# A change to a kernel

A Trainium2 kernel in raw Bass. Each change is traced through the code before it is run; then its result is given, and at the end why.

## The inputs

From the reference program:

~~~python
D_MODEL = 1024
BATCH = 1
SEQ = 512
DEPTH = 2
CTX_LEN = 256
GRID_W = 64
HEAD_DIM = 64
N_HEADS = D_MODEL // HEAD_DIM
CONV_CH = D_MODEL // 2
FOURIER_CH = D_MODEL // 2
FOURIER_GROUP = 64
CONV_WIDTH = 3
WIN_ROWS = 8
WIN_COLS = 16
D_FF = 4 * D_MODEL
N_MOD = 6
EPS = 1e-6
N_META = 16
BLOCK = 128
META_PAD = BLOCK - N_META
ROPE_THETA = 10000.0
NORM_EPS = 1e-6
NEG_INF = -1e30
SWA_HEADS = D_MODEL // (2 * HEAD_DIM)
SWA_KV_HEADS = SWA_HEADS // 4
SWA_GROUP = SWA_HEADS // SWA_KV_HEADS
SWA_WINDOW = 128
SWA_WIDTH = SWA_HEADS * HEAD_DIM
SWA_KV_WIDTH = SWA_KV_HEADS * HEAD_DIM
CONV_CHANNELS = D_MODEL // 2
CONV_WIDTH_2 = 31
CONV_LN_EPS = 1e-5
SB_HEADS = D_MODEL // HEAD_DIM
SB_WIDTH = SB_HEADS * HEAD_DIM
AB_SPLITS = (SWA_WIDTH, SWA_KV_WIDTH, SWA_KV_WIDTH, SWA_WIDTH, 2 * CONV_CHANNELS, CONV_CHANNELS)
AB_IN = sum(AB_SPLITS)
AB_MIX = SWA_WIDTH + CONV_CHANNELS
SB_SPLITS = (SB_WIDTH, SB_WIDTH, SB_WIDTH, SB_WIDTH)
SB_IN = sum(SB_SPLITS)
def setup_inputs(seed=0):
    out = dict(first_inputs(seed))
    for name, value in second_inputs(seed + 1).items():
        if name != "x":
            out[name + "_2"] = value
    return out
def setup_inputs(seed=0):
    import zlib
    import numpy as np
    out = dict(_drawn_inputs(seed))
    spreads = {}
    factors = {'norm_mix_g': 3.977,
     'norm_mlp_g': 17.908,
     'na_q_g': 200.0,
     'na_k_g': 200.0,
     'na_rpb': 200.0,
     'ab_sinks_2': 200.0,
     'ab_conv_ln_b_2': 200.0,
     'meta_tokens_2': 5.068,
     'ab_pre_norm_2': 40.083,
     'ab_conv_b_2': 64.0,
     'ab_conv_ln_g_2': 64.0,
     'ab_post_norm_2': 64.0,
     'sb_pre_norm_2': 56.862,
     'sb_post_norm_2': 64.0,
     'ctx': 6.788,
     'c_ctx': 6.223,
     'na_w_qkv': 5.338,
     'na_w_out': 5.375}
    for name, (base, spread) in spreads.items():
        noise = np.random.default_rng([zlib.crc32(name.encode()), seed]).standard_normal(out[name].shape)
        drawn = base * np.exp(spread * noise) if base else spread * noise
        out[name] = __import__('jax').numpy.asarray(drawn.astype(out[name].dtype))
    for name, factor in factors.items():
        out[name] = (out[name] * factor).astype(out[name].dtype)
    return out
~~~

## The kernel

This version passes the check below. Parts that the changes do not touch are left out, as marked.

~~~python
from contextlib import ExitStack
import numpy as np
import concourse.bass as bass
from concourse import mybir
F32 = mybir.dt.float32
F32R = mybir.dt.float32r
ALU = mybir.AluOpType
ACT = mybir.ActivationFunctionType
AX_X = mybir.AxisListType.X
P = 128
D = 1024
KT_D = D // P
# ... lines 13 to 19 left out
GRID_W, GRID_R = 64, NX // 64
# ... lines 21 to 23 left out
HALF = D // 2
# ... lines 25 to 29 left out
TW = 1024
SW = 776
RPB_R, RPB_C = 15, 31
RPB_PAD = 32
WIDE = 48
TILES = []
ADA_FIRST = 16
def ada_quads(c):
    return [3 * (c // 2)] if c % 2 == 0 else [3 * (c // 2) + 1, 3 * (c // 2) + 2]
def ada_after_up(layer, c, i):
# ... lines 40 to 42 left out
    first = i if c else i - 1
    return tiles[2 * first:2 * first + 2] if first >= 0 else []
# ... lines 45 to 70 left out
    for layer in range(2):
# ... lines 72 to 186 left out
            g(("v4", v, t))
    for m in range(KT_D):
        g(("out4", m))
    g(("postc", 1))
    g(("post", 1))
_groups()
GROUP = {key: i for i, key in enumerate(GROUPS)}
SIDE = [(kind, m) for m in range(KT_D) for kind in (("q", "k0", "k1", "g") if m + 1 < KT_D else ("g",))]
SIDE_AT = {key: i for i, key in enumerate(SIDE)}
SIDE_BANK = 3
NH = (NX + NM) // 2
VEC = {}
def _vec():
    at = 0
    for name, n in (("cond", 16), ("adab0", 96), ("adab1", 96), ("gmix0", 16), ("gmix1", 16), ("gmlp0", 16),
                    ("gmlp1", 16), ("conv3", 12), ("qg", 1), ("kg", 1), ("pre3", 8), ("post3", 8), ("pre4", 8),
                    ("post4", 8), ("conv31", 4 * TAPS), ("convb", 4), ("lng", 4), ("lnb", 4), ("sinks", SWA_HEADS)):
        VEC[name] = (at, n)
        at += n
    return at
NVEC = _vec()
CON = {}
# ... lines 209 to 215 stand in the diff
NCON = _con()
NA_BASE = [0, 8, 24, 32]
NA_KIND = [0, 1, 1, 2]
NA_WIDE = [16, 8, 0]
NA_VT = [(0, 1), (6, 7), (7, 8), (2, 3)]
def build(nc, stream, xT, ctxT, metaT, vecs, consts, d64, ropes, rpb, out):
    with ExitStack() as ctx:
        def sb(name, shape, dt=F32, scope=ctx):
            return scope.enter_context(nc.sbuf_tensor(name, shape, dt))
        def sem(name):
            return ctx.enter_context(nc.semaphore(name))
        def sems(name, n):
            return [sem(f"{name}{i}") for i in range(n)]
        XT = sb("XT", [P, KT_D, N1])
        raw = sb("raw", [P, 4, TW])
        WH = sb("WH", [P, 4, TW], F32R)
        WL = sb("WL", [P, 4, TW], F32R)
        S = sb("S", [P, 4 * SW])
        vec = sb("vec", [P, NVEC])
        con = sb("con", [P, NCON])
        mod = [sb(f"mod{i}", [P, 96]) for i in range(2)]
# ... lines 237 to 243 stand in the diff
        S0, S1, S2, S3 = (S[:, i * SW:(i + 1) * SW] for i in range(4))
        def v(name, j=None, n=1):
            at, width = VEC[name]
            return vec[:, at:at + width] if j is None else vec[:, at + j:at + j + n]
        def c_(name):
            at, width = CON[name]
            return con[:, at:at + width]
        with ExitStack() as s:
            HH1 = sb("HH1", [P, KT_D, N1], F32R, s)
            HL1 = sb("HL1", [P, KT_D, N1], F32R, s)
            GH1 = sb("GH1", [P, KT_D, N1], F32R, s)
            with ExitStack() as s2:
                sb("below_rows", [P, 4, N1], F32, s2)
                ada_rows0 = sb("ada_rows0", [P, 4, 512], F32, s2)
            GL1 = sb("GL1", [P, KT_D, N1], F32R, s)
            FT = sb("FT", [P, 4, N1], F32, s)
            D64 = sb("D64", [P, 2 * P], F32, s)
        with ExitStack() as s:
            with ExitStack() as s2:
                QT1 = sb("QT1", [P, KT_D, NX], F32, s2)
            OH2 = sb("OH2", [P, KT_D, NX], F32R, s)
            KT1 = sb("KT1", [P, KT_D, N1], F32, s)
# ... lines 266 to 311 left out
        def pair(g):
            q, kind = g % 4, GROUPS[g][0]
            flat = ps[:, 2 * q:2 * q + 2, :].rearrange("p b n -> p (b n)")
            half2 = kind in ("in3", "rot", "lnsum", "pw", "out3", "k4")
            return flat[:, 512 - N2 // 2:512 + N2 // 2] if half2 else flat
        def ada_rows(layer, s):
            return (ada_rows0[:, s, :], FT[:, s, 0:512])[layer]
# ... lines 319 to 329 left out
        NA_MASKED = [XT[:, :, at:at + 96].rearrange("p r (a c) -> p r a c", a=3) for at in (NX, NX + 96)]
# ... lines 331 to 362 left out
        cond_mul = sem("cond_mul")
        cond_hi = sem("cond_hi")
# ... lines 365 to 459 left out
        def mod_col(layer, sec, j, e):
            at = 2 * (KT_D * sec + j) + e
            return mod[layer][:, at:at + 1]
# ... lines 463 to 498 left out
        def _(sp):
            rows = stream.rearrange("t p n -> (t p) n")
            for slot in range(4):
                sp.dma_start(raw[:, slot, :], stream[slot]).then_inc(raw_loaded[slot], 16)
            def load_tiles(first, last):
                with sp.Fori(first // 4, last // 4) as i:
                    for slot in range(4):
                        sp.wait_ge(lo_done[slot], i)
                        sp.dma_start(raw[:, slot, :], rows[bass.ds(4 * P * i + P * slot, P), :])\
                          .then_inc(raw_loaded[slot], 16)
            def load_bias(h):
                if h >= 2:
                    sp.wait_ge(bias_done, 3 * (h - 1))
                for r in range(8):
                    at = RPB_PAD + h * RPB_R * RPB_C + r * RPB_C - 16
                    src = bass.AP(rpb.tensor, at, [[1, 16], [RPB_C, 8], [1, WIDE]])
# ... lines 515 to 530 left out
            for n in range(NT // 4 * 4, NT):
                sp.wait_ge(lo_done[n % 4], n // 4)
                sp.dma_start(raw[:, n % 4, :], stream[n]).then_inc(raw_loaded[n % 4], 16)
# ... lines 534 to 538 left out
        def _(pool):
            def split(slot, count):
                pool.wait_ge(hi_done[slot], count)
                nc.gpsimd.tensor_tensor(WL[:, slot, :], raw[:, slot, :], WH[:, slot, :].bitcast(F32),
                                        ALU.subtract).then_inc(lo_done[slot], 1)
            first = ADA_FIRST // 4
# ... lines 545 to 549 left out
            def mask_bias(h, kinds):
# ... lines 551 to 553 left out
                mask = c_("namask").rearrange("p (a c) -> p a c", a=3)
                for a in kinds:
                    at = 16 - NA_WIDE[a]
                    nc.gpsimd.tensor_tensor(NA_MASKED[h % 2][:, :, a, :], NA_BIAS[h % 2][:, :, at:at + 32],
                                            mask[:, a:a + 1, :].broadcast_to([P, 8, 32]), ALU.add).then_inc(bias_done, 1)
            def split_tiles(i0, i1):
                with pool.Fori(i0, i1) as i:
                    for slot in range(4):
                        split(slot, i + 1 - first)
            attention = (TILE["out2", 0] + 3) // 4
            split_tiles(first, attention)
            mask_bias(0, range(3))
            for k in range(NS):
# ... lines 567 to 571 left out
                nc.gpsimd.tensor_tensor(p, p, r.broadcast_to([P, 512]), ALU.mult).then_inc(p_norm, 1)
            sinks = (TILE["out3", 0] + 3) // 4
            split_tiles(attention, sinks)
            for k in range(SS):
# ... lines 576 to 580 left out
                nc.gpsimd.tensor_tensor(p, p, r.broadcast_to([q, n]), ALU.mult).then_inc(p_norm, 1)
# ... lines 582 to 585 left out
            for n in range(NT // 4 * 4, NT):
                split(n % 4, n // 4 + 1 - first)
            post_add(1)
        @block.scalar
        def _(act):
            AHEAD = 3
            def upper(n, q=None, st=0, sg=0):
                slot = n % 4
                act.wait_ge(raw_loaded[slot], 16 * turn(n, q, st) + 16)
# ... lines 595 to 599 left out
                        act.wait_ge(dft_used, i + 1)
                    elif kind == "g4" or kind in ("q4", "k4") and i:
                        last = ("g", i) if kind == "g4" else ("q" if kind == "q4" else "k1", i - 1)
                        act.wait_ge(side_full, SIDE_AT[last] + 1)
                    elif kind == "ada" and i % 4 < 3:
                        count = 3 * (i // 4 - 4 if layer == 0 else i // 4 + 8) + i % 4 + 1
                        act.wait_ge(ada_used, count if q is None else count + 9 * q)
                    else:
                        g = last_group(n - 4)
                        act.wait_ge(ps_full[g % 4], turn(g, q, sg) + 1)
                nc.scalar.activation(WH[:, slot, :], raw[:, slot, :], ACT.Copy).then_inc(hi_done[slot], 1)
            def ahead(n, q=None, st=0, sg=0):
                if n + AHEAD < NT:
                    upper(n + AHEAD, q, st, sg)
            def full(g, q=None, sg=0):
                act.wait_ge(ps_full[g % 4], turn(g, q, sg) + 1)
            def free(g, q=None, sg=0):
                act.wait_ge(ps_free[g % 4], turn(g, q, sg) + 1)
            act.dma_start(vec[:], vecs).then_inc(const_in, 16)
            act.dma_start(con[:], consts).then_inc(const_in, 16)
            act.dma_start(D64[:], d64).then_inc(const_in, 16)
            act.dma_start(XT[:, :, 0:NX], xT.rearrange("(j p) n -> p j n", p=P)).then_inc(x_in, 16)
            act.dma_start(XT[:, :, NX:N1], ctxT.rearrange("(j p) n -> p j n", p=P)).then_inc(x_in, 16)
# ... lines 623 to 629 stand in the diff
                    ins = nc.scalar.activation(ROOT[0:rows, a:b], pair(g)[0:rows, a:b], ACT.Sqrt, bias=c_("eps")[0:rows])
                ins.then_inc(ps_free[g % 4], 1)
            def square(r, j):
                n = NORM_N[r]
                wait_x(act, r, j)
                if j >= 3:
                    act.wait_ge(sq_used, 7 * r + j - 2)
                dst = (S0, S1)[j % 2] if j else S2
                nc.scalar.activation(dst[:, 0:n], XT[:, j, 0:n], ACT.Square).then_inc(sq_done, 1)
            def norm(r, squared=0, after_squares=lambda: None):
                n = NORM_N[r]
                hh = NORM_H[r][0]
                for j in range(squared, KT_D):
                    square(r, j)
                after_squares()
                root(GROUP["normc", r], n)
                for j in range(KT_D):
                    act.wait_ge(tn_done, KT_D * r + j + 1)
                    t = (S0, S1)[j % 2]
                    if NORM_MOD[r] is None:
                        nc.scalar.activation(hh[:, j, 0:n], t[:, 0:n], ACT.Copy).then_inc(h_hi, 1)
                        continue
# ... lines 652 to 659 left out
            for i in range(16):
                ahead(TILE["in1", i])
                g = GROUP["in1", i]
                if i < 4:
                    full(g)
                    nc.scalar.activation(FT[:, i, :], pair(g)[:, 0:N1], ACT.Copy).then_inc(ps_free[g % 4], 1)
                elif i % 3 == 1:
# ... lines 667 to 672 left out
                    nc.scalar.activation(S0[:, 0:N1], pair(g)[:, 0:N1], ACT.Copy).then_inc(ps_free[g % 4], 1)
                for quad, kk in ada_after_in1(i):
                    ahead(TILE["ada", 0, 4 * quad + kk])
                if i >= 4 and i % 3 == 0:
                    j = (i - 4) // 3
                    act.wait_ge(ay_done, j + 1)
                    nc.scalar.activation(GH1[:, j, :], S3[:, 0:N1], ACT.Copy).then_inc(mix_hi, 1)
            for t in range(6):
                g = GROUP["dft1", t]
                full(g)
                nc.scalar.activation(HH1[:].rearrange("p j n -> p (j n)")[:, t * TW:(t + 1) * TW], pair(g),
                                     ACT.Copy).then_inc(u_hi, 1)
            for i in range(6):
                ahead(TILE["dft", i])
            for j in range(4):
                g = GROUP["dft2", j]
                full(g)
                nc.scalar.activation(GH1[:, 4 + j, :], pair(g)[:, 0:N1], ACT.Copy).then_inc(mix_hi, 1)
# ... lines 691 to 718 left out
            def qk_root(i):
# ... lines 720 to 722 left out
                nc.scalar.activation(S3[:, 0:n], pair(g)[:, 0:n], ACT.Sqrt, bias=c_("eps")).then_inc(ps_free[g % 4], 1)
            for i in range(16):
# ... lines 725 to 732 left out
                nc.scalar.activation((S0, S1)[i % 2][:, 0:n], pair(g)[:, 0:n], ACT.Copy).then_inc(raw_copied, 1)
# ... lines 734 to 740 left out
            for w in range(4):
                ahead(TILE["v1", 2 * w])
                for t in range(6):
                    g = GROUP["v1", w, t]
                    full(g)
                    nc.scalar.activation(V1[:, t, 256 * w:256 * w + 256], pair(g)[:, 0:256], ACT.Copy)\
                      .then_inc(ps_free[g % 4], 1)
                ahead(TILE["v1", 2 * w + 1])
            def qk_upper(unit, q, k, used):
# ... lines 750 to 752 left out
                nc.scalar.activation(qs[:, unit % 2, 0, :], q, ACT.Copy)
                nc.scalar.activation(ks[:, unit % 2, 0, :], k, ACT.Copy).then_inc(qk_hi, 1)
# ... lines 755 to 763 left out
            def na_pt(k):
# ... lines 765 to 767 left out
                nc.scalar.activation(NA_PT[k % 2][:, 0:512], ps[:, 3 + k % 2, :], ACT.Copy).then_inc(pt_done, 1)
            def na_out(m):
                act.wait_ge(o_full, 8 * m + 8)
                nc.scalar.activation(OH2[:, m, :], ps[:, 5 + m % 2, :], ACT.Copy).then_inc(o_hi, 1)
# ... lines 772 to 799 left out
            def ln_root():
                g = GROUP["lnsum", 1]
                full(g)
                nc.scalar.activation(LN_ROOT, pair(g)[:, 0:N2], ACT.Sqrt, bias=c_("lneps")).then_inc(ps_free[g % 4], 1)
            def ln_silu(j):
# ... lines 805 to 809 left out
                nc.scalar.activation(CH[:, j, :], CV[:, j, :], ACT.Copy).then_inc(c_hi, 1)
            for i in range(22):
# ... lines 812 to 815 left out
                if i in (8, 9, 10, 11, 12, 13):
# ... lines 817 to 821 left out
                    nc.scalar.activation((S0, S1)[i % 2][:, 0:N2], pair(g)[:, 0:N2], ACT.Copy,
                                         scale=HD ** -0.5 if 9 <= i < 13 else 1.0).then_inc(ps_free[g % 4], 1)
                    if i == 12:
                        act.wait_ge(rope_done, 1)
                        nc.scalar.activation(KR[64:128, 1, :], KR[0:64, 0, :], ACT.Copy).then_inc(kr_swapped, 1)
                        nc.scalar.activation(KR[0:64, 1, :], KR[64:128, 0, :], ACT.Copy).then_inc(kr_swapped, 1)
# ... lines 828 to 840 left out
                if i == 14:
                    g = GROUP["v3"]
                    full(g)
                    nc.scalar.activation(V3[:, 0:4, :].rearrange("p t n -> p (t n)"), pair(g)[:, 0:NX], ACT.Copy)
                    nc.scalar.activation(V3[0:NM, 4, :], pair(g)[0:NM, NX:NX + P], ACT.Copy).then_inc(ps_free[g % 4], 1)
# ... lines 846 to 849 left out
            for m in range(4):
                act.wait_ge(ay_done, 4 + m + 1)
                nc.scalar.activation(HH4[:, 4 + m, 0:N2], (S0, S1)[m % 2][:, 0:N2], ACT.Copy).then_inc(mix_hi, 1)
# ... lines 853 to 865 left out
            def swa_pt(k):
# ... lines 867 to 873 left out
                if w:
                    nc.scalar.activation(dst[:, 0:w], bank[:, 0:w], ACT.Copy).then_inc(pt_done, 1)
                nc.scalar.activation(dst[0:NM, w:w + q], bank[0:NM, w:w + q], ACT.Copy).then_inc(pt_done, 1 if w else 2)
            def swa_out(b):
# ... lines 878 to 880 left out
                nc.scalar.activation(HH4[:, 0:4, b * P:b * P + q], go, ACT.Copy).then_inc(o_hi, 1)
# ... lines 882 to 888 left out
            def post(layer):
# ... lines 890 to 892 left out
                for m in range(KT_D):
# ... lines 894 to 896 left out
                    nc.scalar.activation(y[:, m, 0:n], pair(g)[:, 0:n], ACT.Copy).then_inc(ps_free[g % 4], 1)
# ... lines 898 to 910 left out
            nc.scalar.activation(QS4[:, 0, 0, :], pair(GROUP["q4", 0])[:, 0:NX], ACT.Copy, scale=HD ** -0.5).then_inc(qk_hi, 1)
            full(GROUP["k4", 0])
            nc.scalar.activation(KS4[:, 0, 0, :], pair(GROUP["k4", 0]), ACT.Copy).then_inc(qk_hi, 1)
            for w in range(4):
                ahead(TILE["v4", 2 * w])
                for t, rows in token_tiles(N2):
                    g = GROUP["v4", w, t]
                    full(g)
                    nc.scalar.activation(V4[0:rows, t, 256 * w:256 * w + 256], pair(g)[0:rows, 0:256], ACT.Copy)\
# ... lines 920 to 931 left out
            def sb_pt(k):
# ... lines 933 to 937 left out
                nc.scalar.activation(SB_PT[k % 2][:, 0:w], ps[:, 4 + k % 2, 0:w], ACT.Copy).then_inc(pt_done, 1)
                nc.scalar.activation(SB_PT[k % 2][0:NM, w:w + P], sb_meta(k), ACT.Copy).then_inc(pt_done, 1)
            def sb_out(m):
                act.wait_ge(o_gated, 5 + m + 1)
                nc.scalar.activation(OH5[:, m, :], GO4[:], ACT.Copy).then_inc(o_hi, 1)
            def sb_side(k):
# ... lines 944 to 954 left out
                if kind == "g":
                    ins = nc.scalar.activation(GS4[:], ps[:, SIDE_BANK, :], ACT.Sigmoid)
                elif kind == "q":
                    ins = nc.scalar.activation(QS4[:, (m + 1) % 2, 0, :], ps[:, SIDE_BANK, :], ACT.Copy, scale=HD ** -0.5)
                else:
                    at = NH * (kind == "k1")
                    ins = nc.scalar.activation(KS4[:, (m + 1) % 2, 0, at:at + NH], ps[:, SIDE_BANK, 0:NH], ACT.Copy)
                ins.then_inc(side_hi, 1)
            for k in range(NB + 5):
                if k < NB:
                    sb_sig(k)
                if 2 <= k < NB + 2:
                    sb_pt(k - 2)
                if k >= 3 and (k - 3) % 8 == 7:
                    sb_out((k - 3) // 8)
                if k < NB:
                    sb_side(k)
            post(1)
        @block.vector
        def _(dve):
            def full(g, q=None, sg=0):
                dve.wait_ge(ps_full[g % 4], turn(g, q, sg) + 1)
# ... lines 977 to 991 stand in the diff
                if first:
                    nc.vector.sem_inc(lo_done[3], 1)
            def ada_cols(layer, batch, q=None):
                g = GROUP["adat", layer, batch]
                w = 8 * (4 - layer)
                full(g, q, MLP_G[0])
                cols = slice(w * batch, w * batch + w) if q is None else bass.ds(w * batch + w * q, w)
                at, width = VEC[f"adab{layer}"]
                bias, to = vec[:, at:at + width][:, cols], mod[layer][:, cols]
                if layer == 0 and batch == 0:
                    nc.vector.tensor_tensor(to, pair(g)[:, 0:w], bias, ALU.add).then_inc(ps_free[g % 4], 1)
                    return
                both = pair(g)[:, 0:2 * w].rearrange("p (n a e) -> p n a e", a=2, e=2)
                first = ada_sum[:, 0:w].rearrange("p (n e) -> p n e", e=2)
                nc.vector.tensor_tensor(first, both[:, :, 0, :], bias.rearrange("p (n e) -> p n e", e=2), ALU.add)\
                  .then_inc(ada_added, 1)
                count = batch + 2 * layer + layer
                dve.wait_ge(ada_added, count if q is None else count + q)
                nc.vector.tensor_tensor(to.rearrange("p (n e) -> p n e", e=2), first, both[:, :, 1, :], ALU.add)\
                  .then_inc(ps_free[g % 4], 1)
            def norm_sum(r, j):
                n = NORM_N[r]
# ... lines 1014 to 1017 left out
            def rstd(g, n, done):
                free(g)
                for rows, a, b in token_parts(n):
                    ins = nc.vector.reciprocal(RSTD[0:rows, a:b], ROOT[0:rows, a:b])
                ins.then_inc(done, 1)
            def norm(r):
# ... lines 1024 to 1027 left out
                if NORM_MOD[r] is not None:
                    layer, sec = NORM_MOD[r]
                    free(GROUP["adat", layer, {0: 0, 1: 2, 2: 3, 3: 3}[r]])
                    nc.vector.scalar_tensor_tensor(amul[:], mod[layer][:, 16 * (sec + 1):16 * (sec + 2)], 1.0,
                                                   v(NORM_G[r]), ALU.add, ALU.mult).then_inc(amul_done, 1)
# ... lines 1033 to 1051 left out
                for j in range(KT_D):
# ... lines 1053 to 1056 left out
                    if NORM_MOD[r] is None:
                        nc.vector.scalar_tensor_tensor(t[:, 0:n], XT[:, j, 0:n], v(NORM_G[r], j), pair(g)[:, 0:n],
                                                       ALU.mult, ALU.mult).then_inc(tn_done, 1)
                    else:
                        if n > NX:
                            nc.vector.scalar_tensor_tensor(t[:, NX:n], XT[:, j, NX:n], amul[:, 2 * j + 1:2 * j + 2],
                                                           pair(g)[:, NX:n], ALU.mult, ALU.mult)
                        nc.vector.scalar_tensor_tensor(t[:, 0:NX], XT[:, j, 0:NX], amul[:, 2 * j:2 * j + 1],
                                                       pair(g)[:, 0:NX], ALU.mult, ALU.mult).then_inc(tn_done, 1)
# ... lines 1066 to 1070 left out
            def x_update(g, m, layer, sec, n, q=None, sg=0, order=False):
                full(g, q, sg)
                if n > NX:
                    nc.vector.scalar_tensor_tensor(XT[:, m, NX:n], pair(g)[:, NX:n], mod_col(layer, sec, m, 1),
                                                   XT[:, m, NX:n], ALU.mult, ALU.add)
# ... lines 1076 to 1078 left out
                nc.vector.scalar_tensor_tensor(x, y, mod_col(layer, sec, m, 0), x, ALU.mult, ALU.add)\
# ... lines 1080 to 1095 left out
            for at in (0, NX + 1, N1 + 2):
                nc.vector.memset(S1[:, at:at + 1], 0.0).then_inc(zpad_set, 1)
            for i in range(16):
                g = GROUP["in1", i]
                j = (i - 4) // 3
                if i >= 4 and i % 3 == 2:
# ... lines 1102 to 1105 left out
                    nc.vector.tensor_tensor(S1[:, 1:NX + 1], pair(g)[:, 0:NX], S0[:, 0:NX], ALU.mult)
                    nc.vector.tensor_tensor(S1[:, NX + 2:N1 + 2], pair(g)[:, NX:N1], S0[:, NX:N1], ALU.mult)\
# ... lines 1108 to 1112 left out
                    nc.vector.tensor_scalar(S2[:, 0:w], S1[:, 2:w + 2], v("conv3", j), None, ALU.mult)\
                      .then_inc(conv_step, 1)
                    for tap in (1, 2):
                        dve.wait_ge(conv_step, 3 * j + tap)
                        nc.vector.scalar_tensor_tensor(S2[:, 0:w], S1[:, 2 - tap:w + 2 - tap], v("conv3", 4 * tap + j),
                                                       S2[:, 0:w], ALU.mult, ALU.add).then_inc(conv_step, 1)
                if i >= 4 and i % 3 == 0:
# ... lines 1120 to 1123 left out
                    nc.vector.tensor_tensor(S3[:, 0:NX], pair(g)[:, 0:NX], S2[:, 0:NX], ALU.mult)
                    nc.vector.tensor_tensor(S3[:, NX:N1], pair(g)[:, NX:N1], S2[:, NX + 1:N1 + 1], ALU.mult)\
# ... lines 1126 to 1136 left out
            for t in range(6):
# ... lines 1138 to 1141 left out
                at = slice(t * TW, (t + 1) * TW)
                nc.vector.tensor_tensor(HL1[:].rearrange("p j n -> p (j n)")[:, at], pair(g),
                                        HH1[:].rearrange("p j n -> p (j n)")[:, at].bitcast(F32), ALU.subtract)\
# ... lines 1145 to 1152 left out
            def mlp_up(layer, c, q):
                n = MLP_N[layer]
                hh, hl = hid(layer, c)
                for i in range(4):
# ... lines 1157 to 1161 left out
                    nc.vector.tensor_tensor(s, t, t, ALU.mult).then_inc(hid_sq, 1)
# ... lines 1163 to 1180 left out
            def qk_norm(i):
# ... lines 1182 to 1188 left out
                nc.vector.scalar_tensor_tensor(dst, (S0, S1)[i % 2][:, 0:n], qg8[:] if i < 8 else v("kg"), S3[:, 0:n],
                                               ALU.mult, ALU.mult).then_inc(qk_done, 1)
# ... lines 1191 to 1234 left out
            def conv_taps(j, first, last):
                for k in range(first, last):
                    src = U3[:, j, TAPS - 1 - k:TAPS - 1 - k + N2]
                    w = v("conv31", TAPS * j + k)
                    if k == 0:
                        free(GATE_USE[j])
                        dve.wait_ge(pad_set, 1)
                        nc.vector.tensor_scalar(CV[:, j, :], src, w, v("convb", j), ALU.mult, ALU.add)\
                          .then_inc(cv_step, 1)
                    else:
                        dve.wait_ge(cv_step, TAPS * j + k)
                        nc.vector.scalar_tensor_tensor(CV[:, j, :], src, w, CV[:, j, :], ALU.mult, ALU.add)\
                          .then_inc(cv_step, 1)
            def rotate(i):
# ... lines 1249 to 1253 left out
                nc.vector.tensor_tensor(dst, pair(g)[:, 0:N2], rope[:, 1, :], ALU.mult).then_inc(ps_free[g % 4], 1)
                nc.vector.tensor_tensor(t, t, rope[:, 0, :], ALU.mult).then_inc(rope_cos, 1)
# ... lines 1256 to 1258 left out
            def gate(n):
# ... lines 1260 to 1267 left out
                nc.vector.tensor_tensor(dst, pair(g)[:, 0:N2], (S2, S3)[n % 2][:, 0:N2], ALU.mult)\
                  .then_inc(ps_free[g % 4], 1)
            def ln_center():
                g = GROUP["lnsum", 0]
                full(g)
                nc.vector.tensor_scalar(LN_MEAN, pair(g)[:, 0:N2], 1.0, None, ALU.mult).then_inc(ps_free[g % 4], 1)
# ... lines 1274 to 1276 left out
            def ln_scale():
# ... lines 1278 to 1282 left out
                for j in range(4):
                    nc.vector.scalar_tensor_tensor(CV[:, j, :], CV[:, j, :], v("lng", j), LN_RSTD, ALU.mult, ALU.mult)\
                      .then_inc(ln_t, 1)
            def ln_silu(j):
                dve.wait_ge(ln_sig, j + 1)
                nc.vector.scalar_tensor_tensor(CV[:, j, :], CV[:, j, :], v("lnb", j), (S0, S1)[j % 2][:, 0:N2],
                                               ALU.add, ALU.mult).then_inc(ln_c, 1)
# ... lines 1290 to 1312 left out
            for m in range(4):
# ... lines 1314 to 1316 left out
                nc.vector.tensor_tensor(t, pair(g)[:, 0:N2], SGB[:, m, :], ALU.mult).then_inc(ay_done, 1)
# ... lines 1318 to 1322 left out
            def swa_scores(k):
# ... lines 1324 to 1329 left out
                nc.vector.tensor_tensor(s, s, c_("swamask")[0:q, 0:w], ALU.add).then_inc(s_biased, 1)
# ... lines 1331 to 1333 left out
                nc.vector.tensor_scalar(small[0:q, 4 + k % 3:5 + k % 3], small[0:q, k % 2:k % 2 + 1],
                                        v("sinks", h)[0:q], -1.0, ALU.max, ALU.mult).then_inc(nmx_done, 1)
# ... lines 1336 to 1345 left out
            def swa_gate(b):
# ... lines 1347 to 1352 left out
                nc.vector.tensor_tensor(go, o, SGA[:, :, b * P:b * P + q], ALU.mult).then_inc(o_gated, 1)
# ... lines 1354 to 1369 left out
            def post(layer):
# ... lines 1371 to 1379 left out
                for m in range(KT_D):
                    nc.vector.scalar_tensor_tensor(y[:, m, 0:n], y[:, m, 0:n], v(gain, m), pair(g)[:, 0:n], ALU.mult, ALU.mult)\
# ... lines 1382 to 1391 left out
            nc.vector.scalar_tensor_tensor(QS4[:, 0, 1, :], pair(g)[:, 0:NX], HD ** -0.5, QS4[:, 0, 0, :].bitcast(F32),
                                           ALU.mult, ALU.subtract).then_inc(ps_free[g % 4], 1)
# ... lines 1394 to 1399 left out
            def sb_mask(k):
                dve.wait_ge(s_full, NS + SS + k + 1)
                s = sb_scores(k)[:, 0:P]
                nc.vector.tensor_tensor(s, s, c_("sbmask"), ALU.add).then_inc(s_biased, 1)
            def sb_weights(k):
# ... lines 1405 to 1408 left out
                nc.vector.tensor_tensor_scan(SB_CP[:, 1:n + 1], SB_OM[:, 0:n], SB_OM[:, 0:n], 1.0, ALU.mult, ALU.bypass)\
# ... lines 1410 to 1412 left out
                nc.vector.tensor_tensor(a, a, SB_CP[:, 0:n], ALU.mult).then_inc(p_norm, 1)
            def sb_gate(m):
# ... lines 1415 to 1417 left out
                nc.vector.tensor_tensor(GO4[:], ps[:, 6, :], SG4[:], ALU.mult).then_inc(o_gated, 1)
# ... lines 1419 to 1422 left out
            def sb_side(k):
# ... lines 1424 to 1428 left out
                if kind == "g":
                    ins = nc.vector.tensor_tensor(SG4[:], ps[:, SIDE_BANK, :], GS4[:], ALU.mult)
                elif kind == "q":
                    qs = QS4[:, (m + 1) % 2]
                    ins = nc.vector.scalar_tensor_tensor(qs[:, 1, :], ps[:, SIDE_BANK, :], HD ** -0.5, qs[:, 0, :].bitcast(F32),
                                                         ALU.mult, ALU.subtract)
                else:
                    at = NH * (kind == "k1")
                    ks = KS4[:, (m + 1) % 2]
                    ins = nc.vector.tensor_tensor(ks[:, 1, at:at + NH], ps[:, SIDE_BANK, 0:NH],
                                                  ks[:, 0, at:at + NH].bitcast(F32), ALU.subtract)
# ... lines 1440 to 1451 left out
        def _(pe):
# ... lines 1453 to 1457 left out
            def parts(slot, h):
                return ((WH[:, slot, :], h[0]), (WH[:, slot, :], h[1]), (WL[:, slot, :], h[0]))
            def column_parts(n):
                if n == N2:
                    return slice(0, N2 // 2), slice(N2 // 2, N2)
                return (slice(0, NX), slice(NX, n)) if n > NX else (slice(0, n),)
            def project(g, tile, h, n, depth=KT_D, width=P, col=0, ready=None, q=None, st=0, sg=0):
                weights(tile, q, st)
                empty(g, q, sg)
                for k in range(depth):
                    if ready is not None:
                        ready(k)
                    for i, (w, x) in enumerate(parts(tile % 4, h)):
                        lhs = w[:, k * width + col:k * width + col + P]
                        first, last = k == 0 and i == 0, k == depth - 1 and i == 2
                        for cols in column_parts(n):
                            ins = nc.tensor.matmul(pair(g)[:, cols], lhs, x[:, k, cols], start=first, stop=last)
# ... lines 1475 to 1492 left out
                for cols in column_parts(n):
                    ins = nc.tensor.matmul(pair(g)[:, cols], lhs, rhs[:, cols], start=True, stop=True)
                ins.then_inc(ps_full[g % 4], 1)
            def token_rstd(gc, g, n, rstd_ready, count):
                empty(gc)
                for t, w in token_tiles(n):
                    ins = nc.tensor.matmul(pair(gc)[0:w, t:t + 1], S2[:, t * P:t * P + w], c_("mean")[:, 0:1],
                                           start=True, stop=True)
                ins.then_inc(ps_full[gc % 4], 1)
                empty(g)
                pe.wait_ge(rstd_ready, count)
                for t, w in token_tiles(n):
                    ins = nc.tensor.matmul(pair(g)[:, t * P:t * P + w], RSTD[0:w, t:t + 1].broadcast_to([w, P]),
                                           c_("ident")[0:w, 0:w], start=True, stop=True)
                ins.then_inc(ps_full[g % 4], 1)
            def norm(r):
                pe.wait_ge(sq_used, 7 * r + 7)
                token_rstd(GROUP["normc", r], GROUP["norm", r], NORM_N[r], rstd_done, r + 1)
            def ada_first(quad):
                g = GROUP["adaq", 0, quad]
                empty(g)
                for slot in range(4):
# ... lines 1515 to 1522 stand in the diff
                if kk == 0:
                    empty(g, q, MLP_G[0])
                weights(tile, q, MLP_T[0])
                for kb in range(2):
                    for i, w in enumerate((WH, WL)):
                        ins = nc.tensor.matmul(pair(g)[0:4, 0:512], cond4[:, 2 * kk + kb, :],
                                               w[:, tile % 4, 512 * kb:512 * kb + 512],
                                               start=(kk == 0 and kb == 0 and i == 0), stop=(kk == 3 and kb == 1 and i == 1))
                ins.then_inc(ada_used if kk < 3 else ps_full[g % 4], 1)
            def ada_rows_in(layer, batch, q=None):
                g, last = GROUP["adat", layer, batch], GROUP["adaq", layer, (4 - layer) * (batch + 1) - 1]
                if g - last != 4:
                    empty(g, q, MLP_G[0])
# ... lines 1536 to 1547 stand in the diff
                s0 = t0 % 4
                assert s0 % 2 == 0
                for e in range(2):
                    weights(t0 + e)
                for t, rows in token_tiles(n):
                    g = GROUP[kind, w, t]
                    empty(g)
                    for k in range(KT_D):
                        for i, (x, rhs) in enumerate(((h[0], WH), (h[0], WL), (h[1], WH))):
                            nc_last = k == KT_D - 1 and i == 2
                            ins = nc.tensor.matmul(pair(g)[0:rows, 0:256], x[:, k, t * P:t * P + rows],
                                                   rhs[:, s0:s0 + 2, k * P:(k + 1) * P],
# ... lines 1560 to 1566 stand in the diff
            ada_rows_in(0, 0)
            ada_turn(0, 0)
            pe.wait_ge(cond_lo, 1)
            H1 = (HH1, HL1)
            for i in range(16):
                if i == 0:
                    project_two([(GROUP["in1", j], TILE["in1", j], N1) for j in range(2)], H1, 0)
                elif i > 1:
                    project(GROUP["in1", i], TILE["in1", i], H1, N1)
                for quad, kk in ada_after_in1(i):
                    ada_tile(0, quad, kk)
                if i == 8:
                    ada_rows_in(0, 1)
                    ada_turn(0, 1)
            for i in range(4):
                g = GROUP["in1", i]
                pe.wait_ge(ps_free[g % 4], turn(g) + 1)
            for t in range(6):
                g = GROUP["dft1", t]
                empty(g)
                for j in range(4):
                    ins = nc.tensor.matmul(pair(g)[:, 256 * j:256 * j + 256], FT[:, j, t * P:(t + 1) * P], D64[:],
                                           start=True, stop=True)
# ... lines 1590 to 1651 left out
            def qk_sum(i):
                g = GROUP["qk1", i]
                pe.wait_ge(ps_free[g % 4], turn(g) + 1)
                plain(GROUP["qksum", i], c_("headmean"), S2, NX if i < 8 else N1)
# ... lines 1656 to 1669 left out
            def na_s(k):
# ... lines 1671 to 1674 left out
                rows = slice(64 * e, 64 * e + 64)
                at = GRID_R * NA_BASE[t]
                for to, first in ((0, at), (256, NX)):
                    for i, (a, b) in enumerate(QK_PARTS):
                        q, key = QS1[rows, m % 2, a, t * P:(t + 1) * P], KS1[rows, m % 2, b, first:first + 256]
                        ins = nc.tensor.matmul(ps[:, k % 3, to:to + 256], q, key, start=(i == 0), stop=(i == 2))
                ins.then_inc(s_full, 1)
            def na_t(k):
# ... lines 1683 to 1685 left out
                for i in range(4):
                    ins = nc.tensor.transpose(ps[:, 3 + k % 2, i * P:(i + 1) * P], NA_P[k % 3][:, i * P:(i + 1) * P],
                                              c_("ident"))
                ins.then_inc(pt_full, 1)
            def na_pv(k):
# ... lines 1691 to 1696 left out
                cols = slice((2 * m + e) * HD, (2 * m + e + 1) * HD)
# ... lines 1698 to 1719 left out
            def ln_sum(s):
# ... lines 1721 to 1723 left out
                for j in range(4):
# ... lines 1725 to 1728 left out
                    for cols in column_parts(N2):
                        ins = nc.tensor.matmul(pair(g)[:, cols], c_("lnmean"), x[:, cols], start=(j == 0), stop=(j == 3))
# ... lines 1731 to 1733 left out
            for i in range(22):
# ... lines 1735 to 1742 left out
                if i == 14:
# ... lines 1744 to 1747 left out
                    for t, w in token_tiles(N2):
                        ins = nc.tensor.transpose(pair(g)[0:w, t * P:(t + 1) * P], S1[:, t * P:t * P + w], c_("ident"))
                    ins.then_inc(ps_full[g % 4], 1)
                if 9 <= i < 14:
                    g = GROUP["in3", i - 1]
                    pe.wait_ge(ps_free[g % 4], turn(g) + 1)
                    plain(GROUP["rot", i - 9], c_("rot"), (S0, S1)[(i - 9) % 2], N2)
# ... lines 1755 to 1757 left out
            def swa_s(k):
# ... lines 1759 to 1765 left out
                for first, at, n in parts:
                    for i in pair_of:
                        h = SWA_STEPS[i][1]
                        e, kv = h % 2, h // 4
                        rows = slice(64 * e, 64 * e + 64)
                        key = KR[rows, 0 if e == kv else 1, :]
                        ins = nc.tensor.matmul(ps[0:q, i % 3, at:at + n], QR[rows, h // 2, b * P:b * P + q],
                                               key[:, first:first + n], start=True, stop=True)
                        if first == parts[-1][0]:
                            ins.then_inc(s_full, 1)
            def swa_t(k):
# ... lines 1777 to 1783 left out
                for i in range(SWA_FULL[b]):
                    nc.tensor.transpose(bank[:, i * P:(i + 1) * P], p[:, i * P:(i + 1) * P], c_("ident"))
                nc.tensor.transpose(bank[0:NM, w:w + q], p[0:q, w:w + NM], c_("ident")[0:q, 0:q]).then_inc(pt_full, 1)
            def swa_pv(k):
# ... lines 1788 to 1794 left out
                cols = slice(kv * HD, (kv + 1) * HD)
# ... lines 1796 to 1825 left out
            def sb_side(k):
# ... lines 1827 to 1833 left out
                cols = {"k0": slice(0, NH), "k1": slice(NH, N2)}.get(kind, slice(0, NX))
# ... lines 1835 to 1845 left out
            def sb_s(k):
# ... lines 1847 to 1849 left out
                rows = slice(64 * e, 64 * e + 64)
# ... lines 1851 to 1856 left out
                for i, (x, y) in enumerate(QK_PARTS):
                    q, key = QS4[rows, m % 2, x, b * P:(b + 1) * P], KS4[rows, m % 2, y, b * P:N2]
# ... lines 1859 to 1861 left out
            def sb_t(k):
# ... lines 1863 to 1868 left out
                for i in range(4 - b):
                    nc.tensor.transpose(ps[:, 4 + k % 2, i * P:(i + 1) * P], a[:, i * P:(i + 1) * P], c_("ident"))
                nc.tensor.transpose(sb_meta(k), a[:, w:w + NM], c_("ident")).then_inc(pt_full, 1)
            def sb_pv(k):
# ... lines 1873 to 1877 left out
                cols = slice((2 * m + e) * HD, (2 * m + e + 1) * HD)
# ... lines 1879 to 1882 left out
                nc.tensor.matmul(o, V4[0:NM, 4, cols], pt[0:NM, n * P:(n + 1) * P], start=False, stop=True)\
                  .then_inc(o_full, 1)
            all_empty(GROUP["out4", 0])
            for k in range(NB + 3):
                if k < NB:
                    sb_s(k)
                if 2 <= k < NB + 2:
                    sb_t(k - 2)
                if k >= 3:
                    sb_pv(k - 3)
                if k < NB:
                    sb_side(k)
            pe.wait_ge(o_ready, KT_D + 5 + KT_D)
            post(1)
def shape_constants():
    f = np.float32
    con = {"ident": np.eye(P), "mean": np.full((P, P), 1.0 / D), "lnmean": np.full((P, P), 1.0 / HALF),
           "headmean": np.kron(np.eye(2), np.full((HD, HD), 1.0 / HD)),
           "eps": np.full((P, 1), EPS), "lneps": np.full((P, 1), LN_EPS)}
    rot = np.zeros((P, P))
    for d in range(P):
        if d % HD < HD // 2:
            rot[d + HD // 2, d] = -1.0
# ... lines 1906 to 1911 stand in the diff
        c = NA_BASE[t] + np.arange(32)[None, :]
        start = np.clip(w - (WIN // 2 - 1), 0, GRID_W - WIN)
        na[:, kind] = np.where((c >= start) & (c < start + WIN), 0.0, MASKED)
    i, j = np.arange(P)[:, None], np.arange(P)[None, :]
    con["swamask"] = np.concatenate([np.where(j >= i, 0.0, MASKED), np.where(j < i, 0.0, MASKED)], 1)
    con["sbmask"] = np.where(j > i, 0.0, MASKED)
    con["namask"] = na[:, :, ::-1].reshape(P, 96)
    consts = np.concatenate([con[name] for name in CON], 1).astype(f)
    a = 2 * np.pi * (np.outer(np.arange(HD), np.arange(HD)) % HD) / HD
    d64 = np.concatenate([np.kron(np.eye(2), np.cos(a)), np.kron(np.eye(2), np.sin(a))], 1) * HD ** -0.5
    half = HD // 2
    inv = f(10000.0) ** (-np.arange(half, dtype=f) / f(half))
    pos = (N2 - 1 - np.arange(N2)).astype(f)
    ang = (inv[np.arange(P) % half][:, None] * pos[None, :]).astype(f)
    ropes = np.concatenate([np.cos(ang), np.sin(ang)], 1)
    dft = np.zeros((6, P, TW))
    for n, tiles, first in ((NX, 4, 0), (NC, 2, 4)):
        t = n - 1 - np.arange(n)
        a = 2 * np.pi * (np.outer(t, t) % n) / n
        both = np.concatenate([np.cos(a), -np.sin(a)], 1) * n ** -0.5
        dft[first:first + tiles, :, 0:2 * n] = both.reshape(tiles, P, 2 * n)
    return consts, d64.astype(f), ropes.astype(f), dft.astype(f)
def kernel(**inputs):
    import concourse.bacc as _bacc
    from concourse.bass_utils import run_bass_kernel_spmd as _run
    a = {name: np.asarray(x) for name, x in inputs.items()}
# ... lines 1938 to 1940 left out
    def rows(w, k0, m):
        return w[k0:k0 + 512, 256 * m:256 * m + 256].reshape(4, P, 256).transpose(1, 0, 2).reshape(P, TW)
    def tile(key):
# ... lines 1944 to 1953 left out
        if kind == "down":
            return rows(a["mlp_w2"][key[1]], 512 * key[2], i)
# ... lines 1956 to 1959 left out
        if kind == "pw":
            return rows(a["ab_w_pw2_2"][0], 0, i)
# ... lines 1962 to 1966 left out
    def twice(x):
        return np.repeat(col(x), 2, axis=1)
    vecs = {
        "cond": np.stack([col(a["c"][0]), col(a["c_ctx"])], 2).reshape(P, 16),
# ... lines 1971 to 1973 left out
        "conv3": np.concatenate([col(w) for w in a["ab_conv_w"][0]], 1),
        "qg": np.tile(a["na_q_g"][0], 2)[:, None], "kg": np.tile(a["na_k_g"][0], 2)[:, None],
        "pre3": col(a["ab_pre_norm_2"][0]), "post3": col(a["ab_post_norm_2"][0]),
        "pre4": col(a["sb_pre_norm_2"][0]), "post4": col(a["sb_post_norm_2"][0]),
        "conv31": np.concatenate([a["ab_conv_w_2"][0][:, j * P:(j + 1) * P].T for j in range(4)], 1),
        "convb": col(a["ab_conv_b_2"][0]), "lng": col(a["ab_conv_ln_g_2"][0]), "lnb": col(a["ab_conv_ln_b_2"][0]),
        "sinks": np.tile(a["ab_sinks_2"][0][None, :], (P, 1)),
    }
    arrays = {
        "stream": np.stack([tile(key) for key in TILES]),
        "xT": a["x"][0][::-1].T, "ctxT": a["ctx"][0][::-1].T, "metaT": a["meta_tokens_2"][::-1].T,
        "vecs": np.concatenate([vecs[name] for name in VEC], 1),
        "consts": consts, "d64": d64, "ropes": ropes,
        "rpb": np.pad(a["na_rpb"][0].reshape(-1), RPB_PAD),
    }
    arrays = {name: np.ascontiguousarray(x) for name, x in arrays.items()}
# ... lines 1990 to 1995 left out
    return np.ascontiguousarray(r.results[0]["out"][:, ::-1].T)[None]
~~~

## The check

Each version is built for the chip and then run in the instruction-level simulator with its race detector on. The run must end, and the outputs must be finite and agree with the reference within bounds. A version can fail by a data race, a semaphore race, a deadlock, NaN or inf, wrong values, a read of memory that it has not written, or a refusal by the build. The simulator fills memory that was never written with NaN and refuses most reads of bytes that still belong to an earlier tile.

## Change 1, to the kernel above

~~~diff
--- before.py
+++ after.py
@@ -209,7 +209,7 @@
 def _con():
     at = 0
     for name, n in (("ident", P), ("mean", P), ("lnmean", P), ("headmean", P), ("rot", P), ("namask", 96),
-                    ("swamask", 2 * P), ("sbmask", P), ("eps", 1), ("lneps", 1)):
+                    ("swamask", 2 * P), ("sbmask", P), ("eps", 1), ("lneps", 1), ("adasum", 2)):
         CON[name] = (at, n)
         at += n
     return at
@@ -237,7 +237,7 @@
         ada_sum = sb("ada_sum", [P, 32])
         amul = sb("amul", [P, 16])
         sig_c = sb("sig_c", [P, 16])
-        cond = sb("cond", [P, 16])
+        cond = sb("cond", [P, KT_D, 32])
         cond4 = sb("cond4", [P, KT_D, 4], F32R)
         small = sb("small", [P, 32])
         qg8 = sb("qg8", [P, 1])
@@ -623,7 +623,7 @@
             act.wait_ge(const_in, 48)
             nc.scalar.activation(sig_c[:], v("cond"), ACT.Sigmoid).then_inc(cond_sig, 1)
             act.wait_ge(cond_mul, 1)
-            nc.scalar.activation(cond4[:, :, 0:2], cond[:].rearrange("p (k c) -> p k c", c=2), ACT.Copy).then_inc(cond_hi, 1)
+            nc.scalar.activation(cond4[:, :, 0:2], cond[:, :, 0:2], ACT.Copy).then_inc(cond_hi, 1)
             def root(g, n):
                 full(g)
                 for rows, a, b in token_parts(n):
@@ -977,15 +977,17 @@
             def free(g, q=None, sg=0):
                 dve.wait_ge(ps_free[g % 4], turn(g, q, sg) + 1)
             dve.wait_ge(cond_sig, 1)
-            nc.vector.tensor_tensor(cond[:], sig_c[:], v("cond"), ALU.mult).then_inc(cond_mul, 1)
+            c2 = lambda x: x.rearrange("p (k c) -> p k c", c=2)
+            nc.vector.tensor_tensor(cond[:, :, 0:2], c2(sig_c[:]), c2(v("cond")), ALU.mult).then_inc(cond_mul, 1)
+            nc.vector.memset(cond[:, :, 2:32], 0.0).then_inc(cond_mul, 1)
             dve.wait_ge(cond_hi, 1)
-            nc.vector.tensor_tensor(cond4[:, :, 2:4], cond[:].rearrange("p (k c) -> p k c", c=2),
+            nc.vector.tensor_tensor(cond4[:, :, 2:4], cond[:, :, 0:2],
                                     cond4[:, :, 0:2].bitcast(F32), ALU.subtract).then_inc(cond_lo, 1)
             nc.vector.tensor_scalar(qg8[:], v("qg"), HD ** -0.5, None, ALU.mult).then_inc(qg_done, 1)
             def ada_quad(layer, quad, q=None):
                 g = GROUP["adaq", layer, quad]
                 first = layer == 0 and quad < 4
-                r = 2 if first else 4
+                r = P if first else 4
                 full(g, q, MLP_G[0])
                 nc.vector.tensor_scalar(ada_rows(layer, quad % (4 - layer))[0:r], pair(g)[0:r, 0:512], 1.0, None, ALU.mult)\
                   .then_inc(ps_free[g % 4], 1)
@@ -1515,8 +1517,9 @@
                     pe.wait_ge(raw_loaded[slot], 16 * (quad + 1))
                     for kb in range(2):
                         k = 2 * slot + kb
-                        ins = nc.tensor.matmul(pair(g)[0:2, 0:512], cond[:, 2 * k:2 * k + 2],
-                                               raw[:, slot, 512 * kb:512 * kb + 512], start=(k == 0), stop=(k == KT_D - 1))
+                        rows = slice(32 * (k % 4), 32 * (k % 4) + 32)
+                        ins = nc.tensor.matmul(pair(g)[rows, 0:512], cond[:, k, :], raw[:, slot, 512 * kb:512 * kb + 512],
+                                               start=(k < 4), stop=(k >= 4))
                     ins.then_inc(lo_done[slot] if slot < 3 else ps_full[g % 4], 1)
             def ada_tile(layer, quad, kk, q=None):
                 g, tile = GROUP["adaq", layer, quad], TILE["ada", layer, 4 * quad + kk]
@@ -1536,12 +1539,15 @@
                 pe.wait_ge(ps_free[last % 4], turn(last, q, MLP_G[0]) + 1)
             def ada_turn(layer, batch):
                 g = GROUP["adat", layer, batch]
-                r = 2 if layer == 0 and batch == 0 else 4
                 for n in range(4 - layer):
                     for x in range(4):
-                        at = r * (4 * n + x)
-                        ins = nc.tensor.transpose(pair(g)[:, at:at + r], ada_rows(layer, n)[0:r, x * P:(x + 1) * P],
-                                                  c_("ident")[0:r, 0:r])
+                        rows = ada_rows(layer, n)[:, x * P:(x + 1) * P]
+                        if layer == 0 and batch == 0:
+                            at = 2 * (4 * n + x)
+                            ins = nc.tensor.matmul(pair(g)[:, at:at + 2], rows, c_("adasum"), start=True, stop=True)
+                        else:
+                            at = 4 * (4 * n + x)
+                            ins = nc.tensor.transpose(pair(g)[:, at:at + 4], rows[0:4], c_("ident")[0:4, 0:4])
                 ins.then_inc(ps_full[g % 4], 1)
             def values(kind, h, w, n):
                 t0 = TILE[kind, 2 * w]
@@ -1560,7 +1566,7 @@
                                                    start=(k == 0 and i == 0), stop=nc_last)
                     ins.then_inc(ps_full[g % 4], 1)
             pe.wait_ge(const_in, 48)
-            pe.wait_ge(cond_mul, 1)
+            pe.wait_ge(cond_mul, 2)
             for quad in range(4):
                 ada_first(quad)
             norm(0)
@@ -1906,6 +1912,8 @@
         else:
             rot[d - HD // 2, d] = 1.0
     con["rot"] = rot
+    row = np.arange(P)[:, None] % 32
+    con["adasum"] = row == np.arange(2)[None, :]
     na = np.zeros((P, 3, 32))
     for kind, t in ((0, 0), (1, 1), (2, 3)):
         w = 16 * t + np.arange(P)[:, None] // GRID_R
~~~

### Trace

1. The hunks, in the diff's order.
 - `_con`: constant `adasum`, 2 columns, at the end of `con`.
 - `cond`: from `[P, 16]` to `[P, KT_D, 32]`.
 - ScalarE: `cond4[:, :, 0:2]` is read from `cond[:, :, 0:2]`.
 - VectorE: the product goes to `cond[:, :, 0:2]`, a memset fills `cond[:, :, 2:32]`, and `cond_mul` now reaches 2. The low part of `cond4` reads the new view. `ada_quad` copies P rows, formerly 2, for the first four quads.
 - TensorE `ada_first`: eight matmuls with M = 32, each to a 32-partition quadrant chosen by `k % 4`, with new start and stop flags.
 - `ada_turn`: batch (0, 0) uses a matmul with `adasum` instead of a transpose.
 - TensorE waits `cond_mul` ≥ 2, and `shape_constants` builds `adasum`.

2. Constant. `row == np.arange(2)[None, :]` compares [128,1] with [1,2] and gives [128,2] booleans. `np.concatenate([con[name] for name in CON], 1).astype(f)` follows the order of `CON`, so `adasum` occupies columns 1122 and 1123 as 0.0 or 1.0. The sum before it is 5·128 + 96 + 256 + 128 + 2 = 1122. `con` is loaded by the DMA that is one of the three counted in `const_in`, and TensorE has `pe.wait_ge(const_in, 48)` before any use.

3. Space. `cond` grows from 64 to 1024 bytes per partition and `con` by 8, so 968 bytes in all. The first scope can be formed with N1 = 768. The common tensors come to about 93,800 bytes. HH1, HL1, GH1 and GL1 take 4·24,576, FT 12,288 and D64 1,024, which is 111,616. With the growth this is about 206,400 against about 212,800 usable. The tensors of the later scopes are partly left out, so their totals cannot be formed. Nothing printed shows an overflow.

4. Production of `cond`. The first VectorE instruction writes columns 0 and 1 of all eight k from `c2(sig_c[:])` and `c2(v("cond"))`, both [128,8,2] views of 16 columns. The memset writes the other 30. The two writes are disjoint and cover all 256 columns.
 Could ScalarE pass its wait on the wrong increment? It waits `cond_mul` ≥ 1. VectorE is strict FIFO, so the first increment is the multiplication's, and its bytes are exactly those that ScalarE reads. The memset's later increment only raises a `>=` semaphore.
 VectorE then reads its own product after `cond_hi`, which ScalarE raises only after `cond_mul` ≥ 1. The read-after-write is therefore ordered through a semaphore.

5. TensorE reads all 32 columns of `cond[:, k, :]`. Its wait is `pe.wait_ge(cond_mul, 2)`, which needs both VectorE instructions. No unwritten byte is read there.

6. `ada_first`, by hand.
 - slot 0: k = 0 goes to partitions 0:32 and k = 1 to 32:64.
 - slot 1: k = 2 goes to 64:96 and k = 3 to 96:128. All four have `start=True`.
 - slot 2: k = 4 goes to 0:32 and k = 5 to 32:64.
 - slot 3: k = 6 goes to 64:96 and k = 7 to 96:128. These have `start=False, stop=True`.

 Each output is [32,512] fp32, one full 2 KiB bank. The stationary operand is [128,32] and the moving one [128,512], both fp32.
 Does the start of k = 1 clear the written-bits of k = 0's partial sum? All four groups share a bank and are open together. The Trainium skill's PSUM page gives the zero region as the bank times the 32-partition quadrants written, and says that groups in different quadrants of one bank are independent. M = 32 fills exactly one quadrant at a 32-aligned start, so k = 4 to 7 add to the right sums.

7. Is an output at partition 96 legal, and do concurrent column tiles collide? The Trainium skill's TensorE page lists 0/32/64/96 as tile positions, the column being set by where the output starts. All contractions use 128 rows from partition 0, so these are not different row tiles. Different column tiles may use the same bank on disjoint partitions. The same page states that matmuls start and end in program order, so the one increment on each slot's second matmul still covers both reads of `raw[:, slot, :]`. Slot 3 keeps raising `ps_full`, with VectorE's `sem_inc(lo_done[3], 1)` after it.

8. `ada_quad` with r = 128 reads `pair(g)[0:128, 0:512]`, of which all four quadrants were written. It writes `ada_rows0[:, s, :]`, declared `[P, 4, 512]`, so this is in bounds.
 Does the wider write reach live data? `ada_rows0` lies after `below_rows` (12 KiB), in bytes that `GL1` takes over, at offsets 12 to 20 KiB of GL1's 24 KiB. HH1, HL1 and GH1 come before it, and GL1's 24 KiB ends before FT. The copies for quads 0 to 3 precede the first in1 matmul, because TensorE runs `ada_rows_in(0, 0)` and `ada_turn(0, 0)` first. GL1's data comes from later groups. The same columns were already used on the low partitions, and those partitions share their addresses with GL1. For quads from 4 on r is 4 again, so nothing wide is written late.

9. `ada_turn(0, 0)`: lhsT is `rows`, [128 K, 128 M], and rhs is `adasum`, [128,2]. The output at [m, c] is the sum over the partitions with p % 32 == c, which are p = c, c+32, c+64 and c+96. Those hold k = {0,4}, {1,5}, {2,6} and {3,7} for condition c, so the sum is the full projection. Rows 2 to 31 of each quadrant are products with the zeroed columns, finite zeros, and `adasum` has 0.0 there as well.
 Columns: n = 0, x = 0 gives 0:2; n = 1, x = 2 gives 12:14; n = 3, x = 3 gives 30:32. `ada_cols(0, 0)` reads `[:, 0:w]` with w = 32, which matches. Each `start=True` clears bits, not data, and no column is accumulated afterwards, so the earlier columns survive.
 The order with VectorE's copy is the kept wait in `ada_rows_in` on `ps_free[last % 4]` for quad 3; quads 0 to 2 were copied earlier on the same FIFO.

10. The other branch: at = 4·(4n + x) and `rows[0:4]` with the 4 by 4 identity give the former transposes for every other batch of layer 0 and for layer 1. Rewriting `ada_rows0[0:4]` for quads from 4 on against `ada_turn(0, 0)`'s reads has the old partitions among its targets. The printed `ada_cols` waits `full` for the adat group, which is raised by the last matmul. The loop that places these calls is left out.

11. Weighing. No fault was found. The riskiest new access is the set of four open accumulation groups in one bank, closed by `rows = slice(32 * (k % 4), 32 * (k % 4) + 32)`, which gives each its own quadrant. The padding is closed by the wait for 2 on `cond_mul`. What remains uncertain is the unseen space total of later scopes and the builder's handling of an output at partition 96. The forecast is that the version passes.

Verdict before the run: it passes the check (chance of passing: 84 in 100).

### Result

The version passed the check.

## Why change 1 passed

A near version failed with a data race:

~~~text
RaceCondition: Single-core race (core 0)
READ(cond) without proper synchronization with prior op WRITE(cond) which is DVE instruction #2, but this READ is only synchronized with DVE instructions through #1.
Prior Instruction I-3990 : DVE Memset out=[dt.float32@cond_set+2:[[256, 128], [32, 8], [1, 30]]] mode=Const constant=0  update:S[cond_mul]++1
Current Instruction I-7178 :  PE Matmult wait:S[raw_loaded0]>=16 out=[dt.float32@ps_set:[[4096, 32], [1, 512]]] in=[dt.float32@raw_set:[[4096, 128], [1, 512]], dt.float32@cond_set:[[256, 128], [1, 32]]] start_tensor_calc=True stop_tensor_calc=False tile_size=(128, 32) tile_position=(0, 0) 
~~~

From that version to this one:

~~~diff
--- before.py
+++ after.py
@@ -1567,5 +1567,5 @@
                     ins.then_inc(ps_full[g % 4], 1)
             pe.wait_ge(const_in, 48)
-            pe.wait_ge(cond_mul, 1)
+            pe.wait_ge(cond_mul, 2)
             for quad in range(4):
                 ada_first(quad)
~~~

The most fragile new access is TensorE's read of `cond[:, k, :]`. It takes 32 columns per k, and two VectorE instructions write them: the product fills `cond[:, :, 0:2]`, and the memset fills `cond[:, :, 2:32]`. Each instruction raises `cond_mul` by 1, so only a value of 2 shows that both have finished. `pe.wait_ge(cond_mul, 2)` requires that value.

The near version differs only in that line, where it waits for 1. Its message names the memset (30 columns from offset 2, updating `cond_mul`) as DVE instruction #2. It then says that the PE Matmult reading 32 columns is synchronized only through #1. `raw_loaded0` orders the weights, not this write. The rule comes from the message and from the code's counts. ScalarE may still wait for 1, because it reads only `cond[:, :, 0:2]`, which the first increment covers.

The other new risk is four open accumulation groups in one bank. `rows = slice(32 * (k % 4), 32 * (k % 4) + 32)` gives each its own 32-partition quadrant. The Trainium skill's PSUM page calls groups in different quadrants of one bank independent. `adasum` then adds p % 32 == c across the quadrants, so k and k + 4, held in four quadrants, all reach condition c.

The trace in hindsight. The forecast was right. Step 5 decided it: it matched TensorE's 32-column read to both VectorE instructions through `pe.wait_ge(cond_mul, 2)`, the line the near version lacks. The recount gives 1122 columns before `adasum`, 968 bytes of growth, about 206,400 bytes in the first scope, and output columns 0:2, 12:14 and 30:32, all as stated. Step 11 ranked the four open groups above the padding, although it closed both. Step 3's later scopes and step 10's placement of the calls rested on left-out lines. The pass settles for the build and simulator the space total and the output at partition 96. It does not settle the chip's behaviour there.

To carry over. When a consumer's read is widened to columns that a second instruction fills, check that its wait counts that instruction's increment as well, while a consumer of the first part alone may keep the lower count if both are compute instructions of one engine, with the first part's issued first.
